# A change to a kernel

A Trainium2 kernel in Tile for eight cores. Each change is traced through the code before it is run; then its result is given, and at the end why.

## The inputs

From the reference program:

~~~python
D_MODEL = 1024
BATCH = 1
SEQ = 1024
DEPTH = 2
N_META = 16
SB_HEAD_DIM = 64
SB_WIDTH = D_MODEL // 2
SB_HEADS = SB_WIDTH // SB_HEAD_DIM
SB_BLOCK = 128
S5_WIDTH = D_MODEL - SB_WIDTH
S5_GROUP = 16
S5_GROUPS = S5_WIDTH // S5_GROUP
S5_STATE = 64
DN_HEAD_DIM = 128
DN_WIDTH = D_MODEL
DN_HEADS = DN_WIDTH // DN_HEAD_DIM
DN_CONV = 4
DN_CHUNK = 64
D_FF = 4 * D_MODEL
N_EVEN = (DEPTH + 1) // 2
N_ODD = DEPTH // 2
EPS = 1e-6
kernel_name = 'hybrid_stickbreak_s5_gated_deltanet'
_first_inputs = setup_float32
_narrow_inputs = setup_float32
~~~

The reference program's inputs, by name, type and shape, before any split over the cores:

~~~text
x: bfloat16 [1, 1024, 1024]
meta_tokens: bfloat16 [16, 1024]
pre_mix_norm: bfloat16 [2, 1024]
post_mix_norm: bfloat16 [2, 1024]
pre_mlp_norm: bfloat16 [2, 1024]
post_mlp_norm: bfloat16 [2, 1024]
mlp_w1: bfloat16 [2, 1024, 4096]
mlp_w2: bfloat16 [2, 4096, 1024]
w_in_even: bfloat16 [1, 1024, 2048]
w_out_even: bfloat16 [1, 1024, 1024]
sb_out_norm: bfloat16 [1, 512]
s5_lambda_re: bfloat16 [1, 32, 64]
s5_lambda_im: bfloat16 [1, 32, 64]
s5_log_dt: bfloat16 [1, 32]
s5_b_re: bfloat16 [1, 32, 64, 16]
s5_b_im: bfloat16 [1, 32, 64, 16]
s5_c_re: bfloat16 [1, 32, 16, 64]
s5_c_im: bfloat16 [1, 32, 16, 64]
s5_d: bfloat16 [1, 512]
s5_w_glu: bfloat16 [1, 512, 512]
s5_b_glu: bfloat16 [1, 512]
s5_out_norm: bfloat16 [1, 512]
w_in_odd: bfloat16 [1, 1024, 4112]
dn_conv_w: bfloat16 [1, 4, 3072]
dn_a_log: bfloat16 [1, 8]
dn_dt_bias: bfloat16 [1, 8]
dn_out_norm: bfloat16 [1, 128]
w_out_odd: bfloat16 [1, 1024, 1024]
~~~

## The kernel

This version passes the check below. Parts that the changes do not touch are left out, as marked.

~~~python
import math
from contextlib import ExitStack
import ml_dtypes
import numpy as np
import concourse.bass as bass
from concourse import mybir
from concourse.kernels.custom_comms.mesh import (
    tile_mesh_allgather_device,
    tile_mesh_alltoall_device,
)
BF = mybir.dt.bfloat16
F32 = mybir.dt.float32
AF = mybir.ActivationFunctionType
ALU = mybir.AluOpType
ET = mybir.EngineType
ALL8 = ("core_a", "core_b", "hbm")
GROUPS = [list(range(8))]
NEG = -1.0e30
EPS = 1e-6
PI = math.pi
TAP = None
LNEXP = "natural_log_exp_and_others"
# ... lines 23 to 35 left out
def _constants():
    i = np.arange(128)
    P, C = i[:, None], i[None, :]
    parts, where = [], {}
    def put(name, a):
        where[name] = (sum(p.shape[1] for p in parts), a.shape[1])
        parts.append(a.astype(np.float32))
# ... lines 43 to 65 left out
    def fput(name, a):
        fw[name] = (sum(p.shape[1] for p in fparts), a.shape[1])
        fparts.append(a.astype(np.float32))
# ... lines 69 to 75 left out
def kernel(tc, ins, outs):
    nc = tc.nc
    V, S, G, T = nc.vector, nc.scalar, nc.gpsimd, nc.tensor
# ... lines 79 to 81 left out
    def tap(name, ap):
        if TAP is not None:
            TAP(nc, name, ap)
    persist = tc.tile_pool(name="persist", bufs=1)
    psum_pool = tc.tile_pool(name="psum", bufs=8, space=bass.MemoryType.PSUM)
    with persist as P, psum_pool as PS:
        def bank():
            return PS.tile([128, 512], F32, tag="ps", name="ps")
        def bank16():
            return PS.tile([128, 1024], BF, tag="ps", name="psb")
        pid = nc.sync.partition_id()
        cb = P.tile([128, cb_np.shape[1]], BF, name="cb")
        cf = P.tile([128, cf_np.shape[1]], F32, name="cf")
        ones = P.tile([128, 512], BF, name="ones")
        nones = P.tile([128, 128], BF, name="nones")
        ones32 = P.tile([128, 128], F32, name="ones32")
        eps = P.tile([128, 1], F32, name="eps")
        halfpi = P.tile([128, 1], F32, name="halfpi")
        def C(name, lo=0, n=None):
            o, w = cw[name]
            return cb[:, o + lo : o + (w if n is None else lo + n)]
        def CF(name, lo=0, n=None):
            o, w = fw[name]
            return cf[:, o + lo : o + (w if n is None else lo + n)]
        ident = C("ident")
        wout = P.tile([128, 8, 1024], BF, name="wout")
        hs = P.tile([128, 8, 130], F32, name="hs")
        prm = P.tile([128, 128], F32, name="prm")
        rcv = P.tile([128, 8, 130], BF, name="rcv")
        rcv1 = P.tile([128, 8, 128], BF, name="rcv1")
        hn1 = P.tile([128, 8, 130], BF, name="hn1")
        hnm = hn1
        wd = P.tile([128, 8, 512], BF, name="wd")
        dg = P.tile([128, 12, 128], BF, name="dg")
        wab = P.tile([128, 8, 2], BF, name="wab")
        def table(name):
            tc.keep_in_program_order(S.preload_act_table_set(name))
        def gain(kind, d):
            if kind == PRE_MIX:
                return prme[:, 8 * d : 8 * d + 8]
            return prm[:, 16 * kind + 8 * d : 16 * kind + 8 * d + 8]
        PRE_MIX, POST_MIX, PRE_MLP, POST_MLP = range(4)
        def rsqrt(out, in_, n):
            S.activation(out, in_, AF.Ln, bias=eps[:, 0:1], scale=1.0 / n)
            S.activation(out, out, AF.Exp, scale=-0.5)
        def colsum(sq, nk, N, lhsT):
            ps = bank()
            for k in range(nk):
                T.matmul(ps[:, :N], lhsT=lhsT, rhs=sq[:, k, :], start=(k == 0), stop=(k == nk - 1))
            return ps
        def add_normed(pool, banks, N, g, tok, out, g2=None, rr=None):
            mix = pool.tile([128, 8, N], F32, tag="mix", name="mix")
            sq = pool.tile([128, 8, N], BF, tag="msq", name="msq")
# ... lines 135 to 137 left out
            if g2 is not None:
                hsg = pool.tile([128, 8, N], F32, tag="hsg", name="hsg")
                mixg = pool.tile([128, 8, N], F32, tag="mixg", name="mixg")
                g12 = pool.tile([128, 8], F32, tag="g12", name="g12")
# ... lines 142 to 150 left out
            r = pool.tile([128, N], F32, tag="mr", name="mr")
# ... lines 152 to 157 left out
            def part(m):
                return banks[m // 3][:, (m % 3) * N : (m % 3) * N + N]
# ... lines 160 to 165 left out
            def rb(n):
                return r[:].rearrange("p (o t) -> p o t", o=1).broadcast_to([128, n, N])
# ... lines 168 to 179 left out
        tokd = nc.dram_tensor("tokd", [1, 16], BF)
# ... lines 181 to 186 left out
        def ring_load(n):
            for _ in range(n):
                j = len(ring)
                t = P.tile([128, 4096], BF, tag="ring", name="ring", bufs=8)
                nc.sync.dma_start(t[:].rearrange("p (k f) -> p k f", k=(8, 4)[j % 2]), ring_src[j])
                ring.append(t)
        nc.sync.dma_start(cb[:, 0:128], cb_d[:, 0:128])
        M0 = ExitStack()
        M = M0.enter_context(tc.tile_pool(name="mix0", bufs=1))
        st_ = ExitStack()
        A = st_.enter_context(tc.tile_pool(name="mix0a", bufs=1))
        xT = A.tile([128, 8, 1040], BF, name="xT")
        wi = A.tile([128, 8, 256], BF, name="wi")
        Rw = M.tile([128, 128], BF, name="Rw")
        Rc = M.tile([64, 128], BF, name="Rc")
        Re = M.tile([32, 128], BF, name="Re")
        ldt_b = M.tile([128, 2], BF, name="ldt_b")
        ad_b = M.tile([128, 2], BF, name="ad_b")
# ... lines 205 to 218 left out
        xm = A.tile([16, 1024], BF, name="xm")
        xts = []
        for b in range(8):
            xt = A.tile([128, 1024], BF, tag="xt", name="xt", bufs=8)
# ... lines 223 to 240 left out
        for n_ in ("s5_b_re", "s5_b_im"):
            t = M.tile([128, 2, 16], BF, name=n_ + "_b")
# ... lines 243 to 259 left out
        xo = M.tile([128, 1024], BF, name="xo")
        nc.sync.dma_start(xo[:], ins["x"][0, bass.ds(pid * 128, 128), :])
        xmo = M.tile([2, 1024], BF, name="xmo")
# ... lines 263 to 279 left out
        prme = P.tile([128, 32], F32, name="prme")
# ... lines 281 to 283 left out
        dt_ = M.tile([128, 2], F32, name="dt_")
        S.activation(dt_[:], ldt_b[:], AF.Exp)
        def tl(shape, name, dt=F32):
            return M.tile(shape, dt, name=name)
        def bc(ap, shape, pos):
            dims = "abcd"[: len(ap.shape)]
            lhs = " ".join(dims)
            rhs = list(dims)
            rhs.insert(pos, "z")
            return ap.rearrange("%s -> %s" % (lhs.replace(dims[-1], "(%s z)" % dims[-1]), " ".join(rhs)), z=1).broadcast_to(shape)
        E = G
# ... lines 295 to 301 left out
        MAGIC = 12582912.0
        def reduce_angle(a, shape, name, E=G):
            k = tl(shape, name + "_k")
            E.tensor_scalar(k[:], a, 1.0 / (2 * PI), MAGIC, ALU.mult, ALU.add)
            E.tensor_scalar(k[:], k[:], -MAGIC, None, ALU.add)
            hi = float(np.float32(6.28125))
            lo = 2 * PI - hi
            o = tl(shape, name + "_r")
            V.scalar_tensor_tensor(o[:], k[:], -hi, a, ALU.mult, ALU.add)
            V.scalar_tensor_tensor(o[:], k[:], -lo, o[:], ALU.mult, ALU.add)
            E.tensor_scalar(o[:], o[:], -3.1415925, 3.1415925, ALU.max, ALU.min)
            return o
        def sincos(r, shape, name):
            s_, c_ = tl(shape, name + "_s"), tl(shape, name + "_c")
            ab = tl(shape, name + "_a")
            S.activation(s_[:], r[:], AF.Sin)
            S.activation(ab[:], r[:], AF.Abs)
            S.activation(c_[:], ab[:], AF.Sin, scale=-1.0, bias=halfpi[:, 0:1])
            return s_, c_
# ... lines 321 to 334 left out
        def stats(xt, n, on_act):
            ss = A.tile([128, 1], F32, tag="ssx", name="ssx", bufs=9)
            if on_act:
                junk = A.tile([128, 1024], BF, tag="junk", name="junk", bufs=1)
                S.activation(junk[0:n, :], xt[0:n, :], AF.Square, accum_out=ss[0:n, :])
            else:
                junk = A.tile([128, 1024], BF, tag="junkv", name="junkv", bufs=1)
                V.scalar_tensor_tensor(junk[0:n, :], xt[0:n, :], 1.0, xt[0:n, :], ALU.mult, ALU.mult, accum_out=ss[0:n, :])
            S.activation(ss[0:n, :], ss[0:n, :], AF.Ln, bias=eps[0:n, 0:1], scale=1.0 / 1024)
            S.activation(ss[0:n, :], ss[0:n, :], AF.Exp, scale=-0.5)
            V.tensor_scalar(xt[0:n, :], xt[0:n, :], ss[0:n, 0:1], None, ALU.mult)
# ... lines 346 to 358 left out
        def transposed(xt, n, dst, on_act):
            pst = bank16()
            for k in range(8):
                T.transpose(pst[:, n * k : n * k + n], xt[0:n, 128 * k : 128 * k + 128], ident[0:n, 0:n])
            src = pst[:, : 8 * n].rearrange("p (k t) -> p k t", k=8)
            if on_act:
                S.activation(dst, src, AF.Copy)
            else:
                V.tensor_copy(dst, src)
        CH = ((0, 400), (400, 384), (784, 256))
        qv = M.tile([128, 1152], BF, name="qv")
        kz = M.tile([128, 1152], BF, name="kz")
        u = M.tile([128, 1040], BF, name="u")
# ... lines 372 to 374 left out
        vtok = M.tile([128, 9, 128], BF, name="vtok")
        QG = ((112, 400), (512, 384), (896, 256))
# ... lines 377 to 382 left out
        def scores(ps, kb, qs, n, last):
            T.matmul(ps[:, :n], lhsT=kz[:, 128 * kb : 128 * kb + 128], rhs=qv[:, qs : qs + n], start=True, stop=False, skip_group_check=True)
            diag = qs < 128 * kb + 128
            if kb == 0:
                T.matmul(ps[:, :n], lhsT=C("pad"), rhs=ones[:, 0:n], start=False, stop=(last and not diag), skip_group_check=True)
            if diag:
                e = 128 * kb + 128 - qs
                T.matmul(ps[:, :e], lhsT=ident, rhs=C("causal", 128 - e, e), start=False, stop=last, skip_group_check=True)
        table("softplus")
        sp = {}
        def pass1(gi):
            for _, kb, qs, n in [p for p in plan if p[0] == gi]:
                ps = bank()
                scores(ps, kb, qs, n, True)
                t = M.tile([128, n], BF, name="sp_%d_%d" % (gi, kb))
                S.activation(t[:], ps[:, :n], AF.Softplus)
                sp[gi, kb] = t
        def blocks(lo, hi):
            for b in range(lo, hi):
                c = 16 + 128 * b
                transposed(xts[b], 128, xT[:, :, c : c + 128], False)
# ... lines 404 to 425 left out
        B = st_.enter_context(tc.tile_pool(name="mix0b", bufs=1, reuse_waits="tile"))
        def tb(shape, name, dt=F32):
            return B.tile(shape, dt, name=name)
        snd = B.tile([128, 8, 130], BF, name="snd")
        later = {}
        for gi, (a, w) in enumerate(QG):
            mine = [p for p in plan if p[0] == gi]
            for idx in range(len(mine) - 2, -1, -1):
# ... lines 434 to 437 left out
                else:
                    lt, lq, ln = later[gi, kb2]
                    t = B.tile([128, n2], BF, name="lt_%d_%d" % (gi, kb))
# ... lines 441 to 449 left out
        scal = P.tile([128, 2], F32, name="scal")
        G.tensor_copy(scal[:], ad_b[:])
        cc = M.tile([128, 2, 2, 16], F32, name="cc")
# ... lines 453 to 483 left out
        BR, BI = tl([128, 2, 16], "BR"), tl([128, 2, 16], "BI")
# ... lines 485 to 492 left out
        ZR, ZI = tl([128, 2, 240], "ZR", BF), tl([128, 2, 240], "ZI", BF)
        for z, src in ((ZR, BR), (ZI, BI)):
# ... lines 495 to 508 left out
        CR, CI = tl([128, 4, 9, 16], "CR", BF), tl([128, 4, 9, 16], "CI", BF)
# ... lines 510 to 525 left out
        GT = [tl([128, 4, 128], "GTR", BF), tl([128, 4, 128], "GTI", BF)]
        for z, src in zip(GT, (GRn, GIn)):
# ... lines 528 to 536 left out
        KT = tl([128, 4, 128], "KT", BF)
# ... lines 538 to 557 left out
        U = B.tile([128, 4, 130], BF, name="U")
# ... lines 559 to 577 left out
        vr, vi = vps
# ... lines 579 to 590 left out
        XR, XI = tb([128, 2, 131], "XR", BF), tb([128, 2, 131], "XI", BF)
# ... lines 592 to 600 left out
        for gi, (a, w) in enumerate(QG):
            ops = bank()
            mine = [p for p in plan if p[0] == gi]
            for idx, (_, kb, qs, n) in enumerate(mine):
# ... lines 605 to 610 left out
                wt = B.tile([128, 400], BF, tag="wt", name="wt", bufs=4)
# ... lines 612 to 621 left out
        yg = B.tile([128, 4, 130], BF, name="yg")
        for a in range(2):
            ps = bank()
            for g in range(2):
# ... lines 626 to 628 left out
                T.matmul(o, lhsT=CR[:, q, 1:9, :], rhs=XR[:, a, 0:130], start=False, stop=False)
                T.matmul(o, lhsT=CI[:, q, 1:9, :], rhs=XI[:, a, 0:130], start=False, stop=True)
            S.activation(yg[:, 2 * a : 2 * a + 2, :], ps[:, :260].rearrange("p (g c) -> p g c", g=2), AF.Gelu_apprx_tanh)
        h5 = B.tile([64, 130, 8], BF, name="h5")
# ... lines 633 to 656 left out
        D1 = D1_.enter_context(tc.tile_pool(name="mix1a", bufs=1, reuse_waits="tile"))
        hna = D1.tile([128, 2, 8, 4, 130], BF, name="hna")
        rall = D1.tile([128, 8, 130], F32, name="rall")
        rmine = D1.tile([128, 130], F32, name="rmine")
        rmeta = D1.tile([1, 128], F32, name="rmeta")
        V.memset(rmeta[:, 0:112], 0.0)
        hm = D1.tile([128, 8, 128], BF, name="hm")
        G.memset(hm[:, :, 0:112], 0.0)
        with tc.tile_pool(name="glu", bufs=1, reuse_waits="tile") as Q:
            hb = Q.tile([64, 8], F32, name="hb")
            V.tensor_scalar(hb[:], prm[0:64, 72:80], 0.5, None, ALU.mult)
            gm = Q.tile([128, 8], F32, name="gm")
            V.tensor_scalar(gm[0:64], prm[0:64, 64:72], 0.5, None, ALU.mult)
            V.tensor_copy(gm[64:128], prm[64:128, 64:72])
            th = Q.tile([64, 8, 130], F32, name="thg")
            mg = Q.tile([128, 8, 130], F32, name="mgf")
            mgb = Q.tile([128, 8, 130], BF, name="mgb")
            sqm = Q.tile([128, 8, 130], BF, name="sqm")
            G.tensor_copy(mg[64:128], rcv[64:128])
            for b0 in range(0, 8, 3):
# ... lines 677 to 682 left out
                for j in range(n):
                    S.activation(th[:, b0 + j, :], ps[0:64, 130 * j : 130 * j + 130], AF.Tanh, bias=hb[:, b0 + j : b0 + j + 1], scale=0.5)
                c = slice(b0, b0 + n)
                V.scalar_tensor_tensor(mg[0:64, c], th[:, c], 1.0, rcv[0:64, c], ALU.add, ALU.mult)
                V.tensor_tensor(sqm[:, c], mg[:, c], mg[:, c], ALU.mult)
            table(LNEXP)
            front.__exit__(None, None, None)
            ss = colsum(sqm, 8, 130, C("halves"))
            rm = Q.tile([128, 130], F32, name="rm")
# ... lines 692 to 712 left out
        def mlp(pool, d, N, hn, down, later_loads, aside):
            def up(b):
                w = ring[16 * d + 2 * b][:].rearrange("p (k f) -> p k f", k=8)
                h = pool.tile([128, 4, N], BF, tag="h", name="h", bufs=3)
                for j0 in range(0, 4, 2):
# ... lines 718 to 727 left out
                    r = pool.tile([128, 2, N], BF, tag="relu", name="relu", bufs=3)
                    src = ps[:, : 2 * N].rearrange("p (m t) -> p m t", m=2)
                    S.activation(r[:], src, AF.Relu)
                    V.tensor_tensor(h[:, j0 : j0 + 2, :], r[:], r[:], ALU.mult)
                return h
            h = up(0)
            for b in range(8):
                nxt = up(b + 1) if b < 7 else None
                down(b, ring[16 * d + 2 * b + 1][:].rearrange("p (k f) -> p k f", k=4), h)
                ring_load(later_loads[b])
# ... lines 738 to 740 left out
        with tc.tile_pool(name="mlp0", bufs=1, reuse_waits="tile") as L:
            full = slice(0, 130)
            acc = []
            def down0(b, w, h):
# ... lines 745 to 749 left out
                for k, m in pairs:
                    T.matmul(
# ... lines 752 to 755 left out
                        stop=(b == 7 and k == 3),
                        skip_group_check=True,
                    )
            sq0 = L.tile([128, 8, 130], BF, tag="msq", name="sq0")
            r0, r04 = L.tile([128, 130], F32, name="r0"), L.tile([128, 130], F32, name="r04")
            mlp_parts = (r0, r04)
            def token_factor():
                S.activation(sq0[:], hs[:], AF.Square)
                ss = colsum(sq0, 8, 130, ones[:, 0:128])
                S.activation(r0[:], ss[:, :130], AF.Ln, bias=eps[:, 0:1], scale=1.0 / 1024)
                S.activation(r04[:], r0[:], AF.Exp, scale=-2.0)
                S.activation(r0[:], r0[:], AF.Exp, scale=-1.0)
            mlp(L, 0, 130, hnm, down0, [2] * 4 + [0] * 4, token_factor)
            for k in range(8):
# ... lines 770 to 774 left out
            sq1 = L.tile([128, 8, 130], BF, tag="msq", name="sq1")
# ... lines 776 to 783 left out
            S.activation(sq1[:], hn1[:], AF.Square)
            ss = colsum(sq1, 8, 130, ones[:, 0:128])
            rsqrt(rmine[:], ss[:, :130], 1024)
            tile_mesh_allgather_device(tc, rall[:], rmine[:], "R p f -> S p R f", replica_groups=GROUPS)
        with tc.tile_pool(name="mix1", bufs=1, reuse_waits="tile") as D:
            gn, ad = prm[:, 92:93], scal[:, 0:2]
            for h in range(2):
                V.tensor_copy(
# ... lines 792 to 795 left out
                ring_load(8)
            back = tc.manual_schedule(engines={ET.Activation})
            back.__enter__()
            ab = bank()
            raw = D.tile([128, 3, 1156], BF, name="raw")
            G.memset(raw[:, :, 0:116], 0.0)
            act = D.tile([128, 3, 1152], BF, name="act")
            G.memset(act[:, :, 0:112], 0.0)
            zs = D.tile([128, 1024], BF, name="zs")
            vr = D.tile([128, 1040], F32, name="vr", tag="w32")
            vr2 = D.tile([128, 1040], F32, name="vr2", tag="e32")
            table("silu_and_others")
            def hk(lo, k):
                return hna[:, k // 4, lo : lo + 4, k % 4, 2:130]
            proj = {}
            def project(i, ks):
                if i not in proj:
                    proj[i] = (bank(), bank(), bank() if i < 3 else None)
                b0, b1, bm = proj[i]
                for k in ks:
                    f = dict(start=(k == 0), stop=(k == 7))
                    l = wd[:, k, 128 * i : 128 * i + 128]
                    T.matmul(b0[:], lhsT=l, rhs=hk(0, k), **f)
                    T.matmul(b1[:], lhsT=l, rhs=hk(4, k), **f)
                    if i < 3:
                        T.matmul(bm[:, :16], lhsT=l, rhs=hm[:, k, 112:128], **f)
            def tokens(ap):
                return ap.rearrange("p (r t) -> p r t", r=4)
            def scaled(i):
                b0, b1, bm = proj[i]
                V.tensor_tensor(raw[:, i, 116:132].rearrange("p (r t) -> p r t", t=2), bm[:, :16].rearrange("p (r t) -> p r t", t=2), rall[:, :, 0:2], ALU.mult)
                V.tensor_tensor(tokens(raw[:, i, 132:644]), tokens(b0[:]), rall[:, 0:4, 2:130], ALU.mult)
                V.tensor_tensor(tokens(raw[:, i, 644:1156]), tokens(b1[:]), rall[:, 4:8, 2:130], ALU.mult)
            def conv(i):
                for lo, n in ((112, 16), (128, 512), (640, 512)):
                    ps = bank()
                    for j in range(4):
                        T.matmul(ps[:, :n], lhsT=dg[:, 4 * i + j, :], rhs=raw[:, i, lo + 1 + j : lo + 1 + j + n], start=(j == 0), stop=(j == 3))
                    if i < 2:
                        S.activation(act[:, i, lo : lo + n], ps[:, :n], AF.Silu)
                    else:
                        V.tensor_scalar(vr[:, lo - 112 : lo - 112 + n], ps[:, :n], -80.0, None, ALU.max)
            def sigmoid(e, x):
                S.activation(e, x, AF.Exp, scale=-1.0)
                S.activation(e, e, AF.Ln, bias=1.0)
                S.activation(e, e, AF.Exp, scale=-1.0)
            lo4, hi4 = range(4), range(4, 8)
            project(1, lo4)
            project(0, lo4)
            project(1, hi4)
            scaled(1)
            project(0, hi4)
            scaled(0)
            conv(1)
            conv(0)
            table(LNEXP)
            V.tensor_copy(rmeta[:, 112:128].rearrange("p (r t) -> p r t", t=2), rall[0:1, :, 0:2])
            for c in range(9):
                src = rmeta[:] if c == 0 else rall[0:1, c - 1, 2:130]
                T.matmul(ab[:, 32 + c : 33 + c], lhsT=src, rhs=ones32[0:1, 0:1], start=True, stop=True)
            for c in range(9):
                for k in range(8):
                    src = hm[:, k, :] if c == 0 else hna[:, k // 4, c - 1, k % 4, 2:130]
                    T.matmul(ab[:, 2 * c : 2 * c + 2], lhsT=src, rhs=wab[:, k, :], start=(k == 0), stop=(k == 7))
            rtok = D.tile([128, 9], F32, name="rtok")
            V.tensor_copy(rtok[:], ab[:, 32:41])
            abn = D.tile([128, 9, 2], F32, name="abn")
            V.tensor_tensor(
                abn[:],
                ab[:, :18].rearrange("p (c i) -> p c i", i=2),
                rtok[:].rearrange("p (c o) -> p c o", o=1).broadcast_to([128, 9, 2]),
                ALU.mult,
            )
            project(2, range(8))
            project(3, range(8))
            qT, kT, vT = act[:, 0, :], act[:, 1, :], act[:, 2, :]
            sq = D.tile([128, 2, 1152], BF, name="sq", tag="sq")
            V.tensor_tensor(sq[:], act[:, 0:2, :], act[:, 0:2, :], ALU.mult)
            ssp = bank()
            for i in range(2):
                for c in range(9):
                    T.matmul(ssp[:, 9 * i + c : 9 * i + c + 1], lhsT=sq[:, i, 128 * c : 128 * c + 128], rhs=ones[:, 0:1], start=True, stop=True)
            def sm(name, n=9):
                return D.tile([128, n], F32, name=name)
            lnr = sm("lnr", 18)
            S.activation(lnr[:], ssp[:, :18], AF.Ln, bias=eps[:, 0:1])
            V.tensor_scalar(lnr[:], lnr[:], -0.5, None, ALU.mult)
            lq, lk = lnr[:, 0:9], lnr[:, 9:18]
            spi, spo, spx = sm("spi", 18), sm("spo", 18), sm("spx", 18)
            abv = abn[:].rearrange("p c i -> p i c")
            V.tensor_scalar(spi[:, 0:9], abv[:, 0, :], ad[:, 1:2], None, ALU.add)
            V.tensor_scalar(spi[:, 9:18], abv[:, 1, :], -1.0, None, ALU.mult)
            V.tensor_scalar(spx[:], spi[:], 40.0, None, ALU.min)
            S.activation(spx[:], spx[:], AF.Exp)
            S.activation(spx[:], spx[:], AF.Ln, bias=1.0)
            V.tensor_tensor(spo[:], spi[:], spx[:], ALU.max)
            ea = sm("ea", 1)
            S.activation(ea[:], ad[:, 0:1], AF.Exp)
            V.tensor_scalar(ea[:], ea[:], -1.0, None, ALU.mult)
            gg = sm("gg")
            V.tensor_scalar(gg[:], spo[:, 0:9], ea[:, 0:1], None, ALU.mult)
            gps = bank()
            T.matmul(gps[:, 0:9], lhsT=CF("tri"), rhs=gg[:], start=True, stop=True)
            T.matmul(gps[:, 16:25], lhsT=ones32[:], rhs=gg[:], start=True, stop=True)
            egl = sm("egl")
            S.activation(egl[:], gps[:, 16:25], AF.Exp)
            beta = sm("beta")
            S.activation(beta[:], spo[:, 9:18], AF.Exp, scale=-1.0)
            rowcol = D.tile([128, 4, 9], F32, name="rowcol")
            rowL, colL, colI, tailx = (rowcol[:, i, :] for i in range(4))
            V.tensor_tensor(colL, lk, gps[:, 0:9], ALU.subtract)
            V.tensor_tensor(tailx, colL, gps[:, 16:25], ALU.add)
            V.tensor_tensor(rowL, lk, gps[:, 0:9], ALU.add)
            V.tensor_tensor(rowL, rowL, spo[:, 9:18], ALU.subtract)
            V.tensor_tensor(colI, lq, gps[:, 0:9], ALU.add)
            V.tensor_scalar(colI, colI, -0.5 * math.log(128.0), None, ALU.add)
            kbs, kts = sm("kbs"), sm("kts")
            S.activation(kbs[:], rowL, AF.Exp)
            S.activation(kts[:], tailx, AF.Exp)
            t27 = D.tile([128, 2, 3, 9], BF, name="t27")
            res = D.tile([128, 2, 9], F32, name="res")
            for i, src in enumerate((colL, colI)):
                for j in range(3):
                    V.tensor_copy(t27[:, i, j, :], src if j == 0 else res[:, i, :])
                    if j < 2:
                        V.tensor_tensor(res[:, i, :], src if j == 0 else res[:, i, :], t27[:, i, j, :], ALU.subtract)
            rowsb = D.tile([27, 2, 128], BF, name="rowsb")
            tps = bank16()
            for i in range(2):
                T.transpose(tps[0:27, 128 * i : 128 * i + 128], t27[:, i].rearrange("p j c -> p (j c)"), ident)
            V.tensor_copy(rowsb[:], tps[0:27, 0:256].rearrange("p (i t) -> p i t", i=2))
            def v3(ps):
                return ps[:, :384].rearrange("p (c t) -> p c t", c=3)
            def spread(ps, i, c, **f):
                T.matmul(ps, lhsT=C("i3")[0:27, c : c + 1].broadcast_to([27, 128]), rhs=rowsb[:, i, :], skip_group_check=True, **f)
            back.__exit__(None, None, None)
            L_ = [D.tile([128, 3, 128], BF, name="L%d" % g) for g in range(3)]
            X = [D.tile([128, 3, 128], BF, name="X%d" % g) for g in range(3)]
            Z = [D.tile([128, 3, 128], BF, name="Z%d" % g) for g in range(3)]
            LM = {}
            def masked(lev, g, E):
                LM[lev, g] = D.tile([128, 3, 128], BF, tag="lm%d" % g, name="lm", bufs=3)
                mask = C("lev%d" % lev).rearrange("p (o t) -> p o t", o=1).broadcast_to([128, 3, 128])
                E.tensor_tensor(LM[lev, g][:], L_[g][:], mask, ALU.mult)
            for g in range(3):
                DL = D.tile([128, 3, 128], BF, name="DL", tag="DL", bufs=2)
                pl, kk = bank(), bank()
                for j in range(3):
                    c = 3 * g + j
                    o = slice(128 * j, 128 * j + 128)
                    t = slice(128 * c, 128 * c + 128)
                    spread(pl[:, o], 0, c, start=True, stop=False)
                    T.matmul(pl[:, o], lhsT=ident, rhs=C("strict"), start=False, stop=True, skip_group_check=True)
                    T.matmul(kk[:, o], lhsT=kT[:, t], rhs=kT[:, t], start=True, stop=True)
                for j in range(3):
                    c = 3 * g + j
                    S.activation(DL[:, j, :], pl[:, 128 * j : 128 * j + 128], AF.Exp, bias=rowL[:, c : c + 1])
                V.tensor_tensor(L_[g][:], v3(kk), DL[:], ALU.mult)
                masked(0, g, V)
                masked(1, g, V if g == 2 else G)
            scaled(2)
            conv(2)
            for j in range(2):
                V.tensor_tensor(tokens(zs[:, 512 * j : 512 * j + 512]), tokens(proj[3][j][:]), rall[:, 4 * j : 4 * j + 4, 2:130], ALU.mult)
            V.tensor_scalar(zs[:], zs[:], -80.0, None, ALU.max)
            idb = ident.rearrange("p (o t) -> p o t", o=1).broadcast_to([128, 3, 128])
            for g in range(3):
                pw = bank()
                for j in range(3):
                    T.matmul(pw[:, 128 * j : 128 * j + 128], lhsT=LM[0, g][:, j, :], rhs=ident, start=True, stop=True)
                V.tensor_tensor(Z[g][:], idb, v3(pw), ALU.subtract)
                V.tensor_tensor(X[g][:], idb, LM[0, g][:], ALU.subtract)
            for lev in range(1, 7):
                b = 1 << lev
                def half(ap, odd):
                    return ap.rearrange("p (k z b) -> p k z b", z=2, b=b)[:, :, odd, :]
                def half3(ap, odd):
                    return ap.rearrange("p c (k z b) -> p c k z b", z=2, b=b)[:, :, :, odd, :]
                if lev < 6:
                    for g in range(3):
                        masked(lev + 1, g, V if g == 2 else G)
                pws, ws = [], []
                for g in range(3):
# ... lines 979 to 982 left out
                for g in range(3):
                    W = D.tile([128, 3, 128], BF, name="W", tag="W", bufs=4)
                    S.activation(W[:], v3(pws[g]), AF.Copy)
                    ws.append(W)
                for g in range(3):
# ... lines 988 to 990 left out
                    if lev < 6:
                        for j in range(3):
                            T.matmul(pzx[:, 192 + 64 * j : 256 + 64 * j], lhsT=ws[g][:, j, :], rhs=half(X[g][:, j, :], 0), start=True, stop=True)
                    for i, (M_, odd) in enumerate(((Z, 1), (X, 0))):
                        if i == 0 or lev < 6:
                            v = half3(M_[g][:], odd)
                            V.tensor_tensor(v, v, pzx[:, 192 * i : 192 * i + 192].rearrange("p (c k b) -> p c k b", c=3, b=b), ALU.subtract)
            qg = D.tile([128, 9, 128], BF, name="qg")
            IT = D.tile([128, 9, 128], BF, name="IT")
            for g in range(3):
                cs = slice(3 * g, 3 * g + 3)
                DI = D.tile([128, 3, 128], BF, name="DI", tag="DL", bufs=2)
                pi, kq = bank(), bank()
                for j in range(3):
                    spread(pi[:, 128 * j : 128 * j + 128], 1, 3 * g + j, start=(j == 0), stop=False)
                S.activation(qg[:, cs, :], v3(pi), AF.Exp)
                for j in range(3):
                    c = 3 * g + j
                    o = slice(128 * j, 128 * j + 128)
                    t = slice(128 * c, 128 * c + 128)
                    T.matmul(pi[:, o], lhsT=ident, rhs=C("incl"), start=False, stop=True, skip_group_check=True)
                    T.matmul(kq[:, o], lhsT=kT[:, t], rhs=qT[:, t], start=True, stop=True)
                for j in range(3):
                    c = 3 * g + j
                    S.activation(DI[:, j, :], pi[:, 128 * j : 128 * j + 128], AF.Exp, bias=colL[:, c : c + 1])
                V.tensor_tensor(IT[:, cs, :], v3(kq), DI[:], ALU.mult)
                G.tensor_tensor(qg[:, cs, :], qg[:, cs, :], qT[:, 384 * g : 384 * g + 384].rearrange("p (c t) -> p c t", c=3), ALU.mult)
            e = vr2[:]
            sigmoid(e, vr[:])
            V.tensor_tensor(act[:, 2, 112:1152], vr[:], e, ALU.mult)
            vk = D.tile([128, 9, 256], BF, name="vk")
            ktl = D.tile([128, 9, 128], BF, name="ktl")
            for lo in (0, 4, 8):
                n = min(4, 9 - lo)
                pst = bank16()
                for j in range(n):
                    t = slice(128 * (lo + j), 128 * (lo + j) + 128)
                    T.transpose(pst[:, 256 * j : 256 * j + 128], vT[:, t], ident)
                    T.transpose(pst[:, 256 * j + 128 : 256 * j + 256], kT[:, t], ident)
                for j in range(n):
                    c = lo + j
                    V.tensor_scalar(vk[:, c, 0:128], pst[:, 256 * j : 256 * j + 128], beta[:, c : c + 1], None, ALU.mult)
                    V.tensor_scalar(vk[:, c, 128:256], pst[:, 256 * j + 128 : 256 * j + 256], kbs[:, c : c + 1], None, ALU.mult)
                    S.activation(ktl[:, c, :], pst[:, 256 * j + 128 : 256 * j + 256], AF.Copy, scale=kts[:, c : c + 1])
            vc = D.tile([128, 9, 256], BF, name="vc", tag="sq")
            AT = D.tile([128, 9, 128], BF, name="AT")
            Q2 = D.tile([128, 9, 128], BF, name="Q2")
            st = D.tile([128, 10, 128], BF, name="st")
            G.memset(st[:, 0, :], 0.0)
            oT = [bank(), bank()]
            def operators(c):
                ps = bank()
                T.matmul(ps[:, 0:256], lhsT=Z[c // 3][:, c % 3, :], rhs=vk[:, c, :], start=True, stop=True)
                S.activation(vc[:, c, :], ps[:, 0:256], AF.Copy)
                kcd = vc[:, c, 128:256]
                ps2 = bank()
                T.matmul(ps2[:, 0:128], lhsT=kcd, rhs=ktl[:, c, :], start=True, stop=True)
                T.matmul(ps2[:, 128:256], lhsT=kcd, rhs=IT[:, c, :], start=True, stop=True)
                V.scalar_tensor_tensor(AT[:, c, :], ident, egl[:, c : c + 1], ps2[:, 0:128], ALU.mult, ALU.subtract)
                V.tensor_tensor(Q2[:, c, :], qg[:, c, :], ps2[:, 128:256], ALU.subtract)
            def state(c):
                if c < 8:
                    ps = bank()
                    T.matmul(ps[:, 0:128], lhsT=ktl[:, c, :], rhs=vc[:, c, 0:128], start=True, stop=False)
                    T.matmul(ps[:, 0:128], lhsT=AT[:, c, :], rhs=st[:, c, :], start=False, stop=True)
                    V.tensor_copy(st[:, c + 1, :], ps[:, 0:128])
                if c > 0:
                    o = oT[(c - 1) // 4][:, 128 * ((c - 1) % 4) : 128 * ((c - 1) % 4) + 128]
                    T.matmul(o, lhsT=vc[:, c, 0:128], rhs=IT[:, c, :], start=True, stop=False)
                    T.matmul(o, lhsT=st[:, c, :], rhs=Q2[:, c, :], start=False, stop=True)
            ze = D.tile([128, 1040], F32, name="ze", tag="e32")[:, 0:1024]
            sigmoid(ze, zs[:])
            V.scalar_tensor_tensor(zs[:], zs[:], gn, ze, ALU.mult, ALU.mult)
            operators(0)
            operators(1)
# ... lines 1066 to 1069 left out
            snd1 = D.tile([128, 8, 128], BF, name="snd1")
            ros = D.tile([128, 1040], F32, name="ros", tag="w32")
            for i in range(2):
                so = D.tile([128, 512], BF, tag="so", name="so", bufs=2)
                S.activation(so[:], oT[i][:], AF.Square)
                ss = bank()
                T.matmul(ss[:], lhsT=ones[:, 0:128], rhs=so[:], start=True, stop=True)
                ro = ros[:, 512 * i : 512 * i + 512]
                rsqrt(ro, ss[:], 128)
                V.tensor_tensor(ro, ro, zs[:, 512 * i : 512 * i + 512], ALU.mult)
                V.tensor_tensor(snd1[:, 4 * i : 4 * i + 4, :].rearrange("p r t -> p (r t)"), oT[i][:], ro, ALU.mult)
            tile_mesh_alltoall_device(tc, rcv1[:], snd1[:], replica_groups=GROUPS)
        D1_.close()
        with tc.tile_pool(name="mlp1", bufs=1, reuse_waits="tile") as L:
            gbc = L.tile([128, 1024], BF, name="gbc")
            nc.scalar.dma_start(gbc[:], ins["post_mlp_norm"][1:2, :].broadcast_to([128, 1024]))
            tok = slice(2, 130)
            banks = []
# ... lines 1088 to 1098 left out
            def down1(b, w, h):
                if b == 0:
                    yb.extend(bank() for _ in range(2))
                for k in range(4):
                    for i in range(2):
                        T.matmul(
# ... lines 1105 to 1108 left out
                            stop=(b == 7 and k == 3),
                            skip_group_check=True,
                        )
            sq2 = L.tile([128, 8, 128], BF, tag="msq", name="sq2")
            rt2, rt4 = L.tile([128, 1], F32, name="rt2"), L.tile([128, 1], F32, name="rt4")
            ht = L.tile([128, 1024], F32, name="ht")
            def aside():
                S.activation(sq2[:], hs[:, :, tok], AF.Square)
                ss = bank()
                for k in range(8):
                    T.matmul(ss[:, 0:1], lhsT=sq2[:, k, :], rhs=ones[:, 0:1], start=(k == 0), stop=(k == 7))
                S.activation(rt2[:], ss[:, 0:1], AF.Ln, bias=eps[:, 0:1], scale=1.0 / 1024)
                S.activation(rt4[:], rt2[:], AF.Exp, scale=-2.0)
                S.activation(rt2[:], rt2[:], AF.Exp, scale=-1.0)
                for i in range(2):
                    ps = bank()
                    for j in range(4):
                        T.transpose(ps[:, 128 * j : 128 * j + 128], hs[:, 4 * i + j, 2:130], CF("ident"))
                    V.tensor_copy(ht[:, 512 * i : 512 * i + 512], ps[:])
            mlp(L, 1, 128, hnm[:, :, 0:128], down1, [2] * 4 + [0] * 4, aside)
            accq = L.tile([128, 2], F32, name="accq")
            junk = L.tile([128, 512], BF, name="junkf")
            for i in range(2):
                S.activation(junk[:], yb[i][:], AF.Square, accum_out=accq[:, i : i + 1])
            tot = L.tile([128, 1], F32, name="tot")
            V.tensor_scalar(tot[:], accq[:, 0:1], accq[:, 1:2], rt4[:, 0:1], ALU.add, ALU.mult)
            rsqrt(tot[:], tot[:], 1024)
            V.tensor_tensor(tot[:], tot[:], rt2[:], ALU.mult)
            fin = L.tile([128, 2, 512], BF, name="fin")
            tmp_ = L.tile([128, 1024], F32, name="tmpf")
            every = wout[:].rearrange("p k f -> p (k f)").rearrange("p (h r f) -> p h r f", h=2, r=8)
            for i in range(2):
                c = slice(512 * i, 512 * i + 512)
                V.scalar_tensor_tensor(tmp_[:, c], yb[i][:], tot[:, 0:1], gbc[:, c], ALU.mult, ALU.mult)
                V.tensor_tensor(fin[:, i, :], tmp_[:, c], ht[:, c], ALU.add)
                tile_mesh_allgather_device(tc, every[:, i], fin[:, i, :], "R p f -> S p R f", replica_groups=GROUPS)
                nc.sync.dma_start(outs[0][0][:, c].rearrange("(r p) f -> p r f", p=128), every[:, i])
~~~

## The check

Each version is built for the chip and then run in the instruction-level simulator with its race detector on. The run must end, and the outputs must be finite and agree with the reference within bounds. A version can fail by a data race, a semaphore race, a deadlock, NaN or inf, wrong values, a read of memory that it has not written, or a refusal by the build. The simulator fills memory that was never written with NaN and refuses most reads of bytes that still belong to an earlier tile. Tile gives a tile its slot at its first write; tiles of one tag take their slots in the order in which the code first writes them, while other ready work may be reordered; a deadlock over slots is found when the kernel is built.

## Change 1, to the kernel above

~~~diff
--- before.py
+++ after.py
@@ -796,7 +796,6 @@
                 ring_load(8)
             back = tc.manual_schedule(engines={ET.Activation})
             back.__enter__()
-            ab = bank()
             raw = D.tile([128, 3, 1156], BF, name="raw")
             G.memset(raw[:, :, 0:116], 0.0)
             act = D.tile([128, 3, 1152], BF, name="act")
@@ -804,7 +803,6 @@
             zs = D.tile([128, 1024], BF, name="zs")
             vr = D.tile([128, 1040], F32, name="vr", tag="w32")
             vr2 = D.tile([128, 1040], F32, name="vr2", tag="e32")
-            table("silu_and_others")
             def hk(lo, k):
                 return hna[:, k // 4, lo : lo + 4, k % 4, 2:130]
             proj = {}
@@ -834,66 +832,46 @@
                     if i < 2:
                         S.activation(act[:, i, lo : lo + n], ps[:, :n], AF.Silu)
                     else:
-                        V.tensor_scalar(vr[:, lo - 112 : lo - 112 + n], ps[:, :n], -80.0, None, ALU.max)
+                        S.activation(vr[:, lo - 112 : lo - 112 + n], ps[:, :n], AF.Copy)
             def sigmoid(e, x):
                 S.activation(e, x, AF.Exp, scale=-1.0)
                 S.activation(e, e, AF.Ln, bias=1.0)
                 S.activation(e, e, AF.Exp, scale=-1.0)
+            def sm(name, n=9):
+                return D.tile([128, n], F32, name=name)
             lo4, hi4 = range(4), range(4, 8)
             project(1, lo4)
             project(0, lo4)
             project(1, hi4)
-            scaled(1)
-            project(0, hi4)
-            scaled(0)
-            conv(1)
-            conv(0)
-            table(LNEXP)
+            ab = bank()
             V.tensor_copy(rmeta[:, 112:128].rearrange("p (r t) -> p r t", t=2), rall[0:1, :, 0:2])
-            for c in range(9):
-                src = rmeta[:] if c == 0 else rall[0:1, c - 1, 2:130]
-                T.matmul(ab[:, 32 + c : 33 + c], lhsT=src, rhs=ones32[0:1, 0:1], start=True, stop=True)
             for c in range(9):
                 for k in range(8):
                     src = hm[:, k, :] if c == 0 else hna[:, k // 4, c - 1, k % 4, 2:130]
                     T.matmul(ab[:, 2 * c : 2 * c + 2], lhsT=src, rhs=wab[:, k, :], start=(k == 0), stop=(k == 7))
-            rtok = D.tile([128, 9], F32, name="rtok")
+            for c in range(9):
+                src = rmeta[:] if c == 0 else rall[0:1, c - 1, 2:130]
+                T.matmul(ab[:, 32 + c : 33 + c], lhsT=src, rhs=ones32[0:1, 0:1], start=True, stop=True)
+            rtok = sm("rtok")
             V.tensor_copy(rtok[:], ab[:, 32:41])
-            abn = D.tile([128, 9, 2], F32, name="abn")
+            abn = D.tile([128, 2, 9], F32, name="abn")
             V.tensor_tensor(
                 abn[:],
-                ab[:, :18].rearrange("p (c i) -> p c i", i=2),
-                rtok[:].rearrange("p (c o) -> p c o", o=1).broadcast_to([128, 9, 2]),
+                ab[:, :18].rearrange("p (c i) -> p i c", i=2),
+                rtok[:].rearrange("p (o c) -> p o c", o=1).broadcast_to([128, 2, 9]),
                 ALU.mult,
             )
-            project(2, range(8))
-            project(3, range(8))
-            qT, kT, vT = act[:, 0, :], act[:, 1, :], act[:, 2, :]
-            sq = D.tile([128, 2, 1152], BF, name="sq", tag="sq")
-            V.tensor_tensor(sq[:], act[:, 0:2, :], act[:, 0:2, :], ALU.mult)
-            ssp = bank()
-            for i in range(2):
-                for c in range(9):
-                    T.matmul(ssp[:, 9 * i + c : 9 * i + c + 1], lhsT=sq[:, i, 128 * c : 128 * c + 128], rhs=ones[:, 0:1], start=True, stop=True)
-            def sm(name, n=9):
-                return D.tile([128, n], F32, name=name)
-            lnr = sm("lnr", 18)
-            S.activation(lnr[:], ssp[:, :18], AF.Ln, bias=eps[:, 0:1])
-            V.tensor_scalar(lnr[:], lnr[:], -0.5, None, ALU.mult)
-            lq, lk = lnr[:, 0:9], lnr[:, 9:18]
             spi, spo, spx = sm("spi", 18), sm("spo", 18), sm("spx", 18)
-            abv = abn[:].rearrange("p c i -> p i c")
-            V.tensor_scalar(spi[:, 0:9], abv[:, 0, :], ad[:, 1:2], None, ALU.add)
-            V.tensor_scalar(spi[:, 9:18], abv[:, 1, :], -1.0, None, ALU.mult)
+            V.tensor_scalar(spi[:, 0:9], abn[:, 0, :], ad[:, 1:2], None, ALU.add)
+            V.tensor_scalar(spi[:, 9:18], abn[:, 1, :], -1.0, None, ALU.mult)
             V.tensor_scalar(spx[:], spi[:], 40.0, None, ALU.min)
             S.activation(spx[:], spx[:], AF.Exp)
             S.activation(spx[:], spx[:], AF.Ln, bias=1.0)
             V.tensor_tensor(spo[:], spi[:], spx[:], ALU.max)
             ea = sm("ea", 1)
             S.activation(ea[:], ad[:, 0:1], AF.Exp)
-            V.tensor_scalar(ea[:], ea[:], -1.0, None, ALU.mult)
             gg = sm("gg")
-            V.tensor_scalar(gg[:], spo[:, 0:9], ea[:, 0:1], None, ALU.mult)
+            V.tensor_scalar(gg[:], spo[:, 0:9], ea[:, 0:1], -1.0, ALU.mult, ALU.mult)
             gps = bank()
             T.matmul(gps[:, 0:9], lhsT=CF("tri"), rhs=gg[:], start=True, stop=True)
             T.matmul(gps[:, 16:25], lhsT=ones32[:], rhs=gg[:], start=True, stop=True)
@@ -901,31 +879,52 @@
             S.activation(egl[:], gps[:, 16:25], AF.Exp)
             beta = sm("beta")
             S.activation(beta[:], spo[:, 9:18], AF.Exp, scale=-1.0)
-            rowcol = D.tile([128, 4, 9], F32, name="rowcol")
-            rowL, colL, colI, tailx = (rowcol[:, i, :] for i in range(4))
-            V.tensor_tensor(colL, lk, gps[:, 0:9], ALU.subtract)
-            V.tensor_tensor(tailx, colL, gps[:, 16:25], ALU.add)
-            V.tensor_tensor(rowL, lk, gps[:, 0:9], ALU.add)
-            V.tensor_tensor(rowL, rowL, spo[:, 9:18], ALU.subtract)
-            V.tensor_tensor(colI, lq, gps[:, 0:9], ALU.add)
-            V.tensor_scalar(colI, colI, -0.5 * math.log(128.0), None, ALU.add)
-            kbs, kts = sm("kbs"), sm("kts")
-            S.activation(kbs[:], rowL, AF.Exp)
-            S.activation(kts[:], tailx, AF.Exp)
-            t27 = D.tile([128, 2, 3, 9], BF, name="t27")
+            pre = D.tile([128, 2, 9], F32, name="pre")
+            V.tensor_scalar(pre[:, 0, :], gps[:, 0:9], -0.5 * math.log(128.0), None, ALU.add)
+            V.tensor_scalar(pre[:, 1, :], gps[:, 0:9], -1.0, None, ALU.mult)
+            preL, glast = sm("preL"), sm("glast")
+            V.tensor_tensor(preL[:], gps[:, 0:9], spo[:, 9:18], ALU.subtract)
+            V.tensor_copy(glast[:], gps[:, 16:25])
+            project(0, hi4)
+            scaled(1)
+            scaled(0)
+            table("silu_and_others")
+            conv(1)
+            conv(0)
+            table(LNEXP)
+            qT, kT, vT = act[:, 0, :], act[:, 1, :], act[:, 2, :]
+            sq = D.tile([128, 2, 1152], BF, name="sq", tag="sq")
+            ssp = bank()
+            for i in (1, 0):
+                V.tensor_tensor(sq[:, i, :], act[:, i, :], act[:, i, :], ALU.mult)
+                for c in range(9):
+                    T.matmul(ssp[:, 9 * i + c : 9 * i + c + 1], lhsT=sq[:, i, 128 * c : 128 * c + 128], rhs=ones[:, 0:1], start=True, stop=True)
+            lnr = sm("lnr", 18)
+            S.activation(lnr[:], ssp[:, :18], AF.Ln, bias=eps[:, 0:1])
+            col = D.tile([128, 2, 9], F32, name="col")
+            colI, colL = col[:, 0, :], col[:, 1, :]
+            rowL, tailx = sm("rowL"), sm("tailx")
+            V.scalar_tensor_tensor(col[:], lnr[:].rearrange("p (i c) -> p i c", i=2), -0.5, pre[:], ALU.mult, ALU.add)
+            t27 = D.tile([128, 3, 2, 9], BF, name="t27")
             res = D.tile([128, 2, 9], F32, name="res")
-            for i, src in enumerate((colL, colI)):
-                for j in range(3):
-                    V.tensor_copy(t27[:, i, j, :], src if j == 0 else res[:, i, :])
-                    if j < 2:
-                        V.tensor_tensor(res[:, i, :], src if j == 0 else res[:, i, :], t27[:, i, j, :], ALU.subtract)
+            for j in range(3):
+                V.tensor_copy(t27[:, j], col[:] if j == 0 else res[:])
+                if j < 2:
+                    V.tensor_tensor(res[:], col[:] if j == 0 else res[:], t27[:, j], ALU.subtract)
             rowsb = D.tile([27, 2, 128], BF, name="rowsb")
             tps = bank16()
-            for i in range(2):
-                T.transpose(tps[0:27, 128 * i : 128 * i + 128], t27[:, i].rearrange("p j c -> p (j c)"), ident)
+            for i in (1, 0):
+                T.transpose(tps[0:27, 128 * i : 128 * i + 128], t27[:, :, i, :], ident)
             V.tensor_copy(rowsb[:], tps[0:27, 0:256].rearrange("p (i t) -> p i t", i=2))
+            V.scalar_tensor_tensor(rowL[:], lnr[:, 9:18], -0.5, preL[:], ALU.mult, ALU.add)
+            V.tensor_tensor(tailx[:], colL, glast[:], ALU.add)
+            kbs, kts = sm("kbs"), sm("kts")
+            S.activation(kbs[:], rowL[:], AF.Exp)
+            S.activation(kts[:], tailx[:], AF.Exp)
             def v3(ps):
                 return ps[:, :384].rearrange("p (c t) -> p c t", c=3)
+            def three(name):
+                return C(name).rearrange("p (o t) -> p o t", o=1).broadcast_to([128, 3, 128])
             def spread(ps, i, c, **f):
                 T.matmul(ps, lhsT=C("i3")[0:27, c : c + 1].broadcast_to([27, 128]), rhs=rowsb[:, i, :], skip_group_check=True, **f)
             back.__exit__(None, None, None)
@@ -943,21 +942,26 @@
                 for j in range(3):
                     c = 3 * g + j
                     o = slice(128 * j, 128 * j + 128)
+                    spread(pl[:, o], 1, c, start=(j == 0), stop=False)
+                T.matmul(pl[:, :384], lhsT=ident, rhs=three("strict"), start=False, stop=True, skip_group_check=True)
+                for j in range(3):
+                    c = 3 * g + j
                     t = slice(128 * c, 128 * c + 128)
-                    spread(pl[:, o], 0, c, start=True, stop=False)
-                    T.matmul(pl[:, o], lhsT=ident, rhs=C("strict"), start=False, stop=True, skip_group_check=True)
-                    T.matmul(kk[:, o], lhsT=kT[:, t], rhs=kT[:, t], start=True, stop=True)
+                    T.matmul(kk[:, 128 * j : 128 * j + 128], lhsT=kT[:, t], rhs=kT[:, t], start=True, stop=True)
                 for j in range(3):
                     c = 3 * g + j
                     S.activation(DL[:, j, :], pl[:, 128 * j : 128 * j + 128], AF.Exp, bias=rowL[:, c : c + 1])
                 V.tensor_tensor(L_[g][:], v3(kk), DL[:], ALU.mult)
                 masked(0, g, V)
                 masked(1, g, V if g == 2 else G)
+            project(2, range(8))
             scaled(2)
             conv(2)
+            project(3, range(8))
+            G.tensor_scalar(vr[:], vr[:], -80.0, None, ALU.max)
             for j in range(2):
                 V.tensor_tensor(tokens(zs[:, 512 * j : 512 * j + 512]), tokens(proj[3][j][:]), rall[:, 4 * j : 4 * j + 4, 2:130], ALU.mult)
-            V.tensor_scalar(zs[:], zs[:], -80.0, None, ALU.max)
+            G.tensor_scalar(zs[:], zs[:], -80.0, None, ALU.max)
             idb = ident.rearrange("p (o t) -> p o t", o=1).broadcast_to([128, 3, 128])
             for g in range(3):
                 pw = bank()
@@ -1002,13 +1006,13 @@
                 DI = D.tile([128, 3, 128], BF, name="DI", tag="DL", bufs=2)
                 pi, kq = bank(), bank()
                 for j in range(3):
-                    spread(pi[:, 128 * j : 128 * j + 128], 1, 3 * g + j, start=(j == 0), stop=False)
+                    spread(pi[:, 128 * j : 128 * j + 128], 0, 3 * g + j, start=(j == 0), stop=False)
                 S.activation(qg[:, cs, :], v3(pi), AF.Exp)
+                T.matmul(pi[:, :384], lhsT=ident, rhs=three("incl"), start=False, stop=True, skip_group_check=True)
                 for j in range(3):
                     c = 3 * g + j
                     o = slice(128 * j, 128 * j + 128)
                     t = slice(128 * c, 128 * c + 128)
-                    T.matmul(pi[:, o], lhsT=ident, rhs=C("incl"), start=False, stop=True, skip_group_check=True)
                     T.matmul(kq[:, o], lhsT=kT[:, t], rhs=qT[:, t], start=True, stop=True)
                 for j in range(3):
                     c = 3 * g + j
~~~

### Trace

1. The hunks, in order.
- `ab = bank()` and `table("silu_and_others")` move later.
- `conv(2)` evacuates to `vr` by ScalarE Copy; the clamp to -80 goes to a GpSimd op on `vr[:]`. `sm` moves up.
- The `ab`/gate block moves before `project(0, hi4)`; `abn` becomes [128,2,9]; the negation of `ea` folds into `gg`.
- `pre`, `preL`, `glast`, `col`, `rowL`, `tailx` replace `rowcol`; `t27` becomes [128,3,2,9]; index 0 now means colI and 1 means colL.
- `pl` and `pi` get one 384-column mask matmul each through `three`.
- `project(2)` and `project(3)` move after the first g loop; the `zs` clamp goes to GpSimd.

2. Does tag "ps" with 8 slots still suffice? First writes run: `proj[1]` 3 banks, `proj[0]` 3 banks, `ab`, `gps`. That is 8 first writes, for 8 slots. The ninth is the first `ps` of `conv(1)`. Before it come `project(0, hi4)`, which opens no bank, and `scaled(1)`, which reads `b0, b1, bm` of `proj[1]` and frees three. `scaled(1)` needs `rall` and `project(1, hi4)`, neither waiting on a later bank. `ab` frees after `rtok` and `abn`, `gps` after `glast`. The gate chain from `ab` to `gps` takes no other bank. The first g loop holds `pl, kk`; then `project(2)` takes 3, `conv(2)` 3, and `project(3)` 2, since `bank() if i < 3 else None`. Peak demand after the gate is lower than in the version that held `proj[2]` and `proj[3]` through the gates. No cycle appears.

3. Can ScalarE, held in program order by `manual_schedule`, block itself? Its order is Exp and Ln on `spx`, Exp `ea`, `egl`, `beta`, the silu preload, the Silu calls, the LNEXP preload, Ln on `lnr`, then Exp `kbs`, `kts`. Gate inputs come from PE and VectorE work that reads `hna`, `rall`, `hm` and `wab`. None needs a later ScalarE instruction of this block, so the queue advances.

4. Which activation table is live for the moved Exp and Ln? The last `table(LNEXP)` is in the glu section; the silu preload now follows `beta`. Exp and Ln before it therefore run under LNEXP, Silu under silu, and the rest under LNEXP again. The Copy in `conv(2)` is a filler function; the Trainium skill's ScalarE page says copy sits in every set.

5. Do the `ab` groups damage each other after reordering? For each c, eight matmuls accumulate into columns 2c:2c+2, finished before the next `start`. Then columns 32 to 40 each take one start-and-stop matmul. The Trainium skill's PSUM page says `first_mm` clears bits over the bank and not data; no group is open across another's start. First trip: columns 0:2; last: 16:18; then 40. `rmeta[:, 112:128]` is written by VectorE before its read, and 0:112 by the earlier memset.

6. `pl`: j=0 starts and clears the bank, setting columns 0:128; j=1 has start False and finds bits clear at 128:256, so it overwrites; j=2 likewise at 256:384. Then the matmul over `pl[:, :384]` finds all bits set and adds the strict mask to each. `three("strict")` is [128,3,128] with step 0, 384 columns, under 512; a 3D moving operand against a flat output already appears as `hk(0, k)` into `b0[:]`. For `pi`, the incl matmul follows the Exp into `qg`, and Tile tracks that write after read. The mask reaches each 128 block as before.

7. Algebra, new against old. `pre[:,0]` is gc - 0.5 ln128 and `col[:,0]` = -0.5 lnr_q + that, equal to old colI. `pre[:,1]` = -gc, so `col[:,1]` = -0.5 lnr_k - gc, old colL. `rowL` = -0.5 lnr_k + gc - spo, matching. `tailx` = colL + glast, matching. `gg` = spo * ea * -1, matching. `abn[p,i,c]` = ab[2c+i] * rtok[c]: c=0,i=1 reads column 1; c=8,i=1 reads column 17. Correct.

8. Index swap: do readers follow? `t27[:, :, i, :]` flattens to row 9j+c of 27, the order `i3` expects, as old (j c). `spread(pl, 1)` reads colL; `spread(pi, 0)` reads colI. Bias `rowL` and `colL` keep their roles. All consistent.

9. Is the strided transpose input legal? `t27[:, :, i, :]` is [128,3,9], steps 18 and 1, as a data operand of 27 columns; `CR[:, q, 1:9, :]` is a stationary operand of the same kind for a matmul. Whether the builder's `transpose` insists on a flat input is not shown. The output is 128 contiguous bf16, an even count from a 4-byte boundary, so the paired writes land in place.

10. New operand checks. `sq[:, i, :]` for i=1, 0: each half is written before its nine matmuls; `act[:, i, 0:112]` has the memset. `vr`: conv writes 0:16, 16:528 and 528:1040, all 1040 columns, before the GpSimd clamp; `sigmoid(e, vr[:])` comes later and is ordered by Tile. GpSimd touches only `vr` and `zs`, both SBUF, with max as in `reduce_angle`. VectorE ops on `gps` take one PSUM input each. `raw[:, 2]` gets 116:1156 from `scaled(2)` and 0:116 from the memset before `conv(2)`. `wd`, `hna`, `hm` and `rall` are still allocated at the later projects.

11. Names and space: `lq`, `lk`, `abv` and `rowcol` have no printed reader left. New small tiles add about 144 bytes per partition net, more with padding; the total cannot be formed, but the growth is trivial.

12. Weighing: no printed line yields a certain fault. The riskiest new access is the masked add on `pl[:, :384]`, closed by `start=(j == 0)` in the spreads ahead of it. The bank count is closed by `scaled(1)` before `conv(1)`. What remains is a possible refusal of the 3D transpose input, unsupported by any shown line. The forecast is a pass.

Verdict before the run: it passes the check (chance of passing: 84 in 100).

### Result

The version was refused by the build.

~~~text
AssertionError: matmul: the stationary operand (lhsT) lowers to [[54, 128], [18, 3], [1, 9]], which must be a [K, M] pattern with exactly one free dimension (got 3 dims including the partition dim); slice or rearrange lhsT so its free dims merge (the compiler back end: "RHS AP can only have one free dimension")
~~~

## Trying a fix

Step 9 left open whether `transpose` needs a flat input. The message decides it: the data is the stationary operand and must have one free dimension. With `t27` at [128, 3, 2, 9] a partition row holds 54 elements; `t27[:, :, i, :]` takes 3 values of j at step 18 and 9 of c at step 1. Since 18 is not 9, they cannot merge. The `CR[:, q, 1:9, :]` that step 9 compared merges into 128 contiguous elements. The change set this off by placing i inside j. The transpose needs 27 elements in order 9j+c at one step. Putting i outside j again supplies that, while the joint three-pass split can stay, because VectorE can write and read `t27[:, :, j, :]` as two strided runs of 9.

~~~diff
--- before.py
+++ after.py
@@ -906,14 +906,14 @@
             rowL, tailx = sm("rowL"), sm("tailx")
             V.scalar_tensor_tensor(col[:], lnr[:].rearrange("p (i c) -> p i c", i=2), -0.5, pre[:], ALU.mult, ALU.add)
-            t27 = D.tile([128, 3, 2, 9], BF, name="t27")
+            t27 = D.tile([128, 2, 3, 9], BF, name="t27")
             res = D.tile([128, 2, 9], F32, name="res")
             for j in range(3):
-                V.tensor_copy(t27[:, j], col[:] if j == 0 else res[:])
+                V.tensor_copy(t27[:, :, j, :], col[:] if j == 0 else res[:])
                 if j < 2:
-                    V.tensor_tensor(res[:], col[:] if j == 0 else res[:], t27[:, j], ALU.subtract)
+                    V.tensor_tensor(res[:], col[:] if j == 0 else res[:], t27[:, :, j, :], ALU.subtract)
             rowsb = D.tile([27, 2, 128], BF, name="rowsb")
             tps = bank16()
             for i in (1, 0):
-                T.transpose(tps[0:27, 128 * i : 128 * i + 128], t27[:, :, i, :], ident)
+                T.transpose(tps[0:27, 128 * i : 128 * i + 128], t27[:, i].rearrange("p j c -> p (j c)"), ident)
             V.tensor_copy(rowsb[:], tps[0:27, 0:256].rearrange("p (i t) -> p i t", i=2))
             V.scalar_tensor_tensor(rowL[:], lnr[:, 9:18], -0.5, preL[:], ALU.mult, ALU.add)
~~~

`t27[:, i]` is 27 contiguous elements, the form that the passing kernel transposed, and its rows keep the order 9j+c that `i3` expects. Each pass writes both halves of one j, so all 54 elements are written. The tile's size does not change. The other new stationary operands are plain slices; the broadcast masks are moving operands. What is left is a second fault behind the refusal, in the bank order or the 384-column mask matmuls, which steps 2 and 6 clear. Chance of passing: 88 in 100.

The patched version passed the check.

The pass confirms that the transpose's layout was the only fault that the check finds. The patch cures it and adds no ordering. It gives up only the placing of i inside j: the joint split of `col` and the swapped indices stay, and no other printed line needs mending. The four changed lines were tested together, so none is proven alone, and the patched version was not run on a chip.

## Why change 1 failed

The rule is that the data operand of `T.transpose` is taken as the stationary operand, and that operand may have exactly one free dimension. It comes from the build's message. Before the change, `t27[:, i]` had j directly outside c, so `rearrange("p j c -> p (j c)")` gave one run of 27 contiguous elements.

On a chip. The build refuses this version, so no program exists and nothing reaches a chip.

The trace in hindsight. Step 9 went wrong. It asked whether the builder insists on a flat input and left the question open. It called `CR[:, q, 1:9, :]` "a stationary operand of the same kind". It is not: comparing step with count on both operands would have shown that only the `CR` slice merges. The removed line flattened with `"p j c -> p (j c)"`, which the new layout cannot do.

Step 6 is sound, but its reference `hk(0, k)` concerns the moving operand, which says nothing of `lhsT`. Step 12 named the refusal as what remained, then set it aside as "unsupported by any shown line".

The counts in steps 2 and 11 hold. Step 2's eight banks follow from the printed `bank()` calls in the order of their first writes. Step 11's 144 bytes follow from the printed shapes: `pre`, `preL`, `glast`, `col`, `rowL` and `tailx` add 288 bytes per partition, and the removed `rowcol` gives back 144.

To carry over. When a tile's dimensions are reordered and a slice of it feeds the data operand of a TensorE transpose or a matmul's `lhsT`, compute the remaining free steps and check that each outer step equals the inner step times the inner count.
